# A change to a kernel

A Trainium2 kernel in raw Bass. Each change is traced through the code before it is run; then its result is given, and at the end why.

## The inputs

From the reference program:

~~~python
D_MODEL = 2048
BATCH = 1
SEQ = 256
DEPTH = 1
CHUNK = 64
Q_BLOCK = 128
MLA_HEADS = 8
MLA_Q_LORA = 512
MLA_KV_LORA = 256
MLA_NOPE = 128
MLA_ROPE = 64
MLA_V = 128
ROPE_THETA = 10000.0
FOX_HEADS = 8
FOX_HEAD_DIM = 128
D_FF = 4 * D_MODEL
EPS = 1e-6
OFF_CQ = 0
OFF_CKV = OFF_CQ + MLA_Q_LORA
OFF_KR = OFF_CKV + MLA_KV_LORA
OFF_FQ = OFF_KR + MLA_ROPE
OFF_FK = OFF_FQ + FOX_HEADS * FOX_HEAD_DIM
OFF_FV = OFF_FK + FOX_HEADS * FOX_HEAD_DIM
OFF_FF = OFF_FV + FOX_HEADS * FOX_HEAD_DIM
OFF_G = OFF_FF + FOX_HEADS
D_IN = OFF_G + 2 * D_MODEL
kernel_name = "hybrid_mla_fox_gated_block"
_drawn_inputs = setup_inputs
def setup_inputs(seed: int = 0) -> dict:
    key = jax.random.key(seed)
    ks = jax.random.split(key, 20)
    f32 = jnp.float32
    def w(k, shape, fan_in):
        return jax.random.normal(k, shape, f32) * (fan_in ** -0.5)
    def gain(k, shape):
        return 1.0 + 0.02 * jax.random.normal(k, shape, f32)
    return {
        "x": jax.random.normal(ks[0], (BATCH, SEQ, D_MODEL), f32),
        "attn_norm": gain(ks[1], (DEPTH, D_MODEL)),
        "w_in": w(ks[2], (DEPTH, D_MODEL, D_IN), D_MODEL),
        "fox_f_bias": jax.random.uniform(ks[3], (DEPTH, FOX_HEADS), f32, 1.0, 6.0),
        "q_norm": gain(ks[4], (DEPTH, MLA_Q_LORA)),
        "w_uq": w(ks[5], (DEPTH, MLA_Q_LORA, MLA_HEADS * (MLA_NOPE + MLA_ROPE)), MLA_Q_LORA),
        "kv_norm": gain(ks[6], (DEPTH, MLA_KV_LORA)),
        "w_ukv": w(ks[7], (DEPTH, MLA_KV_LORA, MLA_HEADS * (MLA_NOPE + MLA_V)), MLA_KV_LORA),
        "w_mla_branch": w(ks[8], (DEPTH, MLA_HEADS * MLA_V, D_MODEL), MLA_HEADS * MLA_V),
        "w_fox_branch": w(ks[9], (DEPTH, FOX_HEADS * FOX_HEAD_DIM, D_MODEL), FOX_HEADS * FOX_HEAD_DIM),
        "w_out": w(ks[10], (DEPTH, D_MODEL, D_MODEL), D_MODEL),
        "mlp_norm": gain(ks[11], (DEPTH, D_MODEL)),
        "w_up": w(ks[12], (DEPTH, D_MODEL, D_FF), D_MODEL),
        "w_down": w(ks[13], (DEPTH, D_FF, D_MODEL), D_FF),
        "final_norm": gain(ks[14], (D_MODEL,)),
    }
def setup_inputs(seed=0):
    import zlib
    import numpy as np
    out = dict(_drawn_inputs(seed))
    spreads = {}
    factors = {'attn_norm': 8.0, 'q_norm': 8.0, 'kv_norm': 8.0, 'mlp_norm': 9.471, 'final_norm': 7.739}
    for name, (base, spread) in spreads.items():
        noise = np.random.default_rng([zlib.crc32(name.encode()), seed]).standard_normal(out[name].shape)
        drawn = base * np.exp(spread * noise) if base else spread * noise
        out[name] = __import__('jax').numpy.asarray(drawn.astype(out[name].dtype))
    for name, factor in factors.items():
        out[name] = (out[name] * factor).astype(out[name].dtype)
    return out
~~~

## The kernel

This version passes the check below. Parts that the changes do not touch are left out, as marked.

~~~python
import math
from contextlib import ExitStack
import numpy as np
import concourse.bass as bass
from concourse import mybir
F32 = mybir.dt.float32
F32R = mybir.dt.float32r
ALU = mybir.AluOpType
ACT = mybir.ActivationFunctionType
AX = mybir.AxisListType
P = 128
D = 2048
T = 256
TB = T // P
CHUNK = 64
HEADS = 8
DH = 128
ROPE = 64
Q_LORA, KV_LORA = 512, 256
D_FF = 4 * D
ROPE_THETA = 10000.0
EPS = 1e-6
KT = D // P
KQ, KKV = Q_LORA // P, KV_LORA // P
OFF_CKV = Q_LORA
OFF_KR = OFF_CKV + KV_LORA
OFF_FQ = OFF_KR + ROPE
OFF_FK = OFF_FQ + HEADS * DH
OFF_FV = OFF_FK + HEADS * DH
OFF_FF = OFF_FV + HEADS * DH
OFF_G = OFF_FF + HEADS
SLABS, COLS = 4, 256
UNIT = SLABS * COLS
RING = 4
WARM_UPS = 7
MLP_PARTS = 2
# ... lines 37 to 40 left out
FF = ROPE
class Stage:
    def __init__(self, name, groups, units):
        self.name, self.groups, self.units = name, groups, units
        self.g0 = self.u0 = 0
# ... lines 46 to 67 left out
        s.g0, s.u0 = g, u
# ... lines 69 to 71 left out
STAGES, N_GROUPS, N_UNITS = make_stages()
S = {s.name: s for s in STAGES}
assert N_UNITS % RING == 0
def make_due():
    due = [[] for _ in range(N_UNITS)]
    for s in STAGES:
        lead = RING if s.units > 1 else RING - 1
        for g in range(s.groups):
            last = s.u0 + (g // 2 if s.units == 0.5 else (g + 1) * s.units - 1)
# ... lines 81 to 87 left out
C_SIN = C_COS + T
C_ONE = C_SIN + T
# ... lines 90 to 94 left out
C_COUNT = C_EPS + 1
# ... lines 96 to 106 left out
    for col, keep in ((C_MASK_FOX, p[None, :] <= p[:, None]),
                      (C_MASK_MLA, p[None, :] // CHUNK <= p[:, None] // CHUNK)):
# ... lines 109 to 128 left out
def program(nc, stream, x_t, consts, gains, out_t):
# ... lines 130 to 133 left out
    raw = at("raw", 0, RING, SLABS, COLS)
    hl = at("hl", 16 * kib, RING, SLABS, 2, COLS, dt=F32R)
    H = 48 * kib
    o_fox = at("o_fox", H, HEADS, 2, T, dt=F32R)
    resid = at("resid", H, KT, T)
    o = H + 16 * kib
    cst = at("cst", o, C_COUNT)
# ... lines 141 to 143 left out
    zsum = at("zsum", o + 13 * kib, 2, T)
# ... lines 145 to 149 left out
    assert C_COUNT * 4 <= 8 * kib and G_COUNT * 4 <= 512
    A = o + 25 * kib
# ... lines 152 to 154 left out
    v_mla = at("v_mla", A + 16 * kib, TB, HEADS * DH)
# ... lines 156 to 160 left out
    v_fox = at("v_fox", B + 16 * kib, TB, HEADS * DH)
    cq_hl = at("cq_hl", B + 24 * kib, KQ, 2, T, dt=F32R)
# ... lines 163 to 166 left out
    u_hl = at("u_hl", A, D_FF // P // MLP_PARTS, 2, T, dt=F32R)
    C = B + 32 * kib
    x_in = at("x_in", C, KT, T)
    gate = at("gate", C, 2 * KT, T)
    cq_z = at("cq_z", C, KQ, T)
    ckv_z = at("ckv_z", C + 4 * kib, KKV, T)
    cq_sq = at("cq_sq", C + 6 * kib, KQ, T)
    ckv_sq = at("ckv_sq", C + 10 * kib, KKV, T)
    cq_n = at("cq_n", C + 12 * kib, KQ, T)
    ckv_n = at("ckv_n", C + 16 * kib, KKV, T)
# ... lines 177 to 185 left out
    E = C + 32 * kib
    ckv_hl = at("ckv_hl", E, KKV, 2, T, dt=F32R)
# ... lines 188 to 191 left out
    std_col = at("std_col", E + 14 * kib, 5, TB)
    rstd_col = at("rstd_col", E + 14 * kib + 64, 5, TB)
    sq = at("sq", E + 15 * kib, 2, T)
    sq_sum = at("sq_sum", E + 17 * kib, 2, 2, T)
    assert sbuf0 + E + 21 * kib <= nc.sbuf_usable_end, (sbuf0 + E + 21 * kib, nc.sbuf_usable_end)
    ctx = ExitStack()
    with ctx:
        sem = lambda name: ctx.enter_context(nc.semaphore(name))
        bank = ctx.enter_context(nc.psum_tensor("bank", [P, 8, 512], F32))
        unit_loaded = [sem(f"unit_loaded{i}") for i in range(RING)]
        unit_hi = sem("unit_hi")
        unit_split = sem("unit_split")
        halves_used = sem("halves_used")
        group_low = sem("group_low")
        group_out = sem("group_out")
        consts_in = sem("consts_in")
        x_loaded = [sem(f"x_loaded{i}") for i in range(4)]
        X_LOADED = (32, 16, 16, 16)
        resid_in = sem("resid_in")
        zeroed = sem("zeroed")
# ... lines 212 to 217 stand in the diff
        rstd_col_done = sem("rstd_col_done")
        rstd_spread = sem("rstd_spread")
        rstd_ready = sem("rstd_ready")
        scaled = sem("scaled")
        normed = sem("normed")
        norm_hi = sem("norm_hi")
        norm_split = sem("norm_split")
        rope_ready = sem("rope_ready")
        pair_used = sem("pair_used")
# ... lines 227 to 233 left out
        prob_ready = sem("prob_ready")
        transposed = sem("transposed")
        prob_t_ready = sem("prob_t_ready")
        mixed = sem("mixed")
        o_hi = sem("o_hi")
        o_split = sem("o_split")
        gate_done = sem("gate_done")
        full_ready = sem("full_ready")
        full_hi = sem("full_hi")
# ... lines 243 to 248 stand in the diff
        resid_split = sem("resid_split")
        gain_done = sem("gain_done")
        final_done = sem("final_done")
        stored = sem("stored")
        vec_step = sem("vec_step")
        pool_step = sem("pool_step")
        qr_swapped = sem("qr_swapped")
        block = ctx.enter_context(nc.Block())
        FULL0 = {"y_mla": 0}
        for i in range(MLP_PARTS):
            FULL0[f"up{i}"] = S["y_mla"].groups + i * FF_GROUPS
        X_NORM, Q_NORM, KV_NORM, MLP_NORM, LAST_NORM = range(5)
        NORMED0 = {Q_NORM: 0, KV_NORM: KQ // 2}
        SPLIT0 = {Q_NORM: 0, KV_NORM: KQ}
        RESID0 = {"w_out": 0, "down0": S["w_out"].groups, "down1": 2 * S["w_out"].groups}
        OUT_PIECES = [slice(0, 1), *(slice(k, k + 2) for k in range(1, KT - 1, 2)), slice(KT - 1, KT)]
        FROM_X = ("cq", "ckv", "krff", "fq", "fk", "fv", "gates")
        SHORT0, SHORT_GROUPS = S["uq_nope"].g0, S["y_fox"].g0 - S["uq_nope"].g0
        def run(eng, stage, first, last, body):
            if 2 * stage.units % RING:
                for g in range(first, last):
                    body(g, g)
                return
            if (last - first) % 2:
                body(first, first)
                first += 1
            if last - first == 2:
                body(first, first)
                body(first + 1, first + 1)
            elif last > first:
                with eng.Fori(0, (last - first) // 2) as i:
                    body(i * 2 + first, first)
                    body(i * 2 + (first + 1), first + 1)
        def slots_of(stage, g, j):
            if stage.units == 0.5:
                return [(stage.u0 + g // 2, (stage.u0 + j // 2) % RING)]
            n = stage.units
            return [(g * n + (stage.u0 + k), (stage.u0 + j * n + k) % RING) for k in range(n)]
        def unit_index(stage, g, k):
            return stage.u0 + g // 2 if stage.units == 0.5 else stage.u0 + g * stage.units + k
        LOOP_FROM = {"fk": 2, "gates": 10, "y_mla": 3, "up0": 2}
        def walk(eng, split, take):
            for stage in STAGES:
                def turn(g, j, stage=stage):
                    if stage.units == 0.5 and j % 2:
                        return
                    for k in range(max(1, int(stage.units))):
# ... lines 296 to 298 left out
                first = LOOP_FROM.get(stage.name, 0)
                while first < stage.groups and any(
                        s is not stage for k in range(max(1, int(stage.units)))
                        for s, _ in DUE[unit_index(stage, first, k)]):
                    first += 1
                if stage.name in ("cq", "fq", "y_fox"):
                    first = stage.groups
                last = stage.groups - (2 if stage is STAGES[-1] else 0)
                for g in range(min(first, stage.groups)):
                    turn(g, g)
                if first < last:
                    run(eng, stage, first, last, turn)
                    first = last
                for g in range(first, stage.groups):
# ... lines 313 to 321 stand in the diff
            if 2 <= n < 4:
                pe.wait_ge(o_split, HEADS // 2)
            elif 4 <= n < SHORT_GROUPS:
                pe.wait_ge(group_out, g + (stage.g0 - 3))
            elif stage.g0 + j >= 2:
                pe.wait_ge(group_out, g + (stage.g0 - 1))
        def halves_until(stage, g):
            halves = int(2 * stage.units)
            return g * halves + (int(2 * stage.u0) + halves)
        @block.sync
        def _(sp):
# ... lines 333 to 339 stand in the diff
                    sp.dma_start(raw[:, k], stream[bass.ds(turn * RING + k, 1)].rearrange("a p s c -> p (a s) c"))\
                      .then_inc(unit_loaded[k], 16)
            for i, tiles in enumerate(OUT_PIECES):
                sp.wait_ge(final_done, i + 1)
                sp.dma_start(out_t[:, tiles], final[:, tiles]).then_inc(stored, 16)
            sp.wait_ge(stored, 16 * len(OUT_PIECES))
        @block.gpsimd
        def _(pool):
            nc.gpsimd.memset(k_rope[:], 0.0).then_inc(zeroed, 1)
            for i in range(4):
                x4 = x_in[:, 4 * i:4 * i + 4]
                pool.wait_ge(x_loaded[i], X_LOADED[i])
                nc.gpsimd.tensor_tensor(x_sq[:, i], x4, x4, ALU.mult).then_inc(x_squared, 1)
                if i:
                    pool.wait_ge(x_squared, 2 * i)
                    nc.gpsimd.tensor_tensor(x_sq[:, 0], x_sq[:, 0], x_sq[:, i], ALU.add).then_inc(x_squared, 1)
            pool.wait_ge(x_squared, 7)
            nc.gpsimd.tensor_tensor(x_sq[:, 0, 0:2], x_sq[:, 0, 0:2], x_sq[:, 0, 2:4],
                                    ALU.add).then_inc(squares_ready, 1)
# ... lines 359 to 370 stand in the diff
            for g in range(S["y_fox"].groups):
                gs = slice(KT + 2 * g, KT + 2 * g + 2)
                pool.wait_ge(group_out, S["y_fox"].g0 + g + 1)
                nc.gpsimd.tensor_tensor(gate[:, gs], gate[:, gs], pair_sum[:, g % 2], ALU.mult).then_inc(pair_used, 1)
            pool.wait_ge(halves_used, halves_until(S["y_fox"], S["y_fox"].groups - 1))
            pool.dma_start(resid[:], x_t).then_inc(resid_in, 16)
            done = S["y_fox"].groups
            pool.wait_ge(pair_used, done)
            for g in range(S["y_mla"].groups):
                pool.wait_ge(group_out, S["y_mla"].g0 + g + 1)
                gs = slice(2 * g, 2 * g + 2)
                nc.gpsimd.tensor_tensor(gate[:, gs], gate[:, gs], pair_sum[:, g % 2], ALU.mult).then_inc(pair_used, 1)
# ... lines 383 to 385 left out
                nc.gpsimd.tensor_tensor(full[:, g % 2], gate[:, gs], gate[:, KT + 2 * g:KT + 2 * g + 2],
                                        ALU.add).then_inc(full_ready, 1)
        @block.tensor
        def _(pe):
            def norm_sum(norm, b, tiles):
                if norm == MLP_NORM:
                    pe.wait_ge(resid_summed, S["w_out"].groups)
                else:
                    pe.wait_ge(squares_ready, norm + 1)
                for tb in range(TB):
                    for i, tile in enumerate(tiles):
                        last = nc.tensor.matmul(bank[:, b, T + tb:T + tb + 1], tile[:, tb * P:tb * P + P],
# ... lines 398 to 410 stand in the diff
                for tb in range(TB):
                    last = nc.tensor.transpose(bank[:, b, tb * P:tb * P + P],
# ... lines 413 to 418 stand in the diff
                k = 0
                units = slots_of(stage, g, j)
                for ui, (n, slot) in enumerate(units):
                    pe.wait_ge(unit_split, n + 1)
                    slabs = range(SLABS)
                    if stage.units == 0.5:
# ... lines 425 to 437 stand in the diff
                                                     start=first, stop=False)
# ... lines 439 to 448 stand in the diff
                assert k == k_tiles
            def x_ready(ui):
                pe.wait_ge(x_split, ui + 1)
            def x_ready_then_sum(ui):
# ... lines 453 to 459 stand in the diff
                    spread(Q_NORM, 4)
                    spread(KV_NORM, 5)
            def resid_ready(ui):
                pe.wait_ge(resid_split, 2 * (ui + 1))
                if ui == 3:
                    norm_sum(MLP_NORM, 4, [sq_sum[:, 0, k] for k in range(2)])
            def spread_mlp(ui):
                if ui == 0:
                    spread(MLP_NORM, 4)
            def plain(stage, tile, k_tiles, first=0, last=None, **kw):
                last = stage.groups if last is None else last
                def body(g, j):
                    group(stage, g, j, lambda k: tile[:, k], k_tiles, **kw)
                run(pe, stage, first, last, body)
            def scores(i, branch):
# ... lines 475 to 481 left out
                for hh in range(2):
                    h = 2 * i + hh
                    for qs, ks, c0 in ((slice(0, P), slice(0, P), 0), (slice(P, T), slice(0, T), P)):
                        dst = bank[:, 4 + hh, c0:c0 + ks.stop]
                        if branch == "fox":
                            nc.tensor.matmul(dst, fq[:, h, qs], fk[:, h, ks], start=True, stop=False)
                            last = nc.tensor.matmul(dst, left[:, qs], right[:, hh, ks], start=False, stop=True)
                        else:
                            nc.tensor.matmul(dst, qn[:, h, qs], kn[:, h, ks], start=True, stop=False)
                            last = nc.tensor.matmul(dst, qr[:, i, qs], k_rope[:, hh, ks], start=False, stop=True)
                last.then_inc(scored, 1)
            def transposes(i, branch):
                done = i + 4 * (branch == "mla")
                pe.wait_ge(prob_ready, done + 1)
                if done:
                    pe.wait_ge(o_split, done)
                for hh in range(2):
                    for piece in range(3):
                        last = nc.tensor.transpose(bank[:, 6 + hh, piece * P:piece * P + P],
                                                   prob[:, hh, piece], cst[:, C_IDENT:C_IDENT + P])
                last.then_inc(transposed, 1)
            def mix(i, branch):
                v = v_fox if branch == "fox" else v_mla
                if i == 0 and branch == "fox":
                    pe.wait_ge(scaled, S["fv"].g0 + S["fv"].groups)
                elif i == 0:
                    pe.wait_ge(group_out, S["ukv_v"].g0 + S["ukv_v"].groups)
                pe.wait_ge(prob_t_ready, i + 4 * (branch == "mla") + 1)
                for hh in range(2):
                    cs = slice((2 * i + hh) * DH, (2 * i + hh + 1) * DH)
                    nc.tensor.matmul(bank[:, 6, hh * T:hh * T + T], v[:, 0, cs],
                                     prob_t[:, hh, 0:2].rearrange("p b q -> p (b q)"), start=True, stop=False)
                    last = nc.tensor.matmul(bank[:, 6, hh * T + P:hh * T + T], v[:, 1, cs],
                                            prob_t[:, hh, 2], start=False, stop=True)
                last.then_inc(mixed, 1)
# ... lines 517 to 523 left out
                            scores(g // 2 + 1, branch)
                    else:
                        mix(g // 2, branch)
            pe.wait_ge(zeroed, 1)
            for _ in range(WARM_UPS):
                nc.tensor.matmul(bank[:, 7, 0:T], k_rope[:, 0, 0:P], k_rope[:, 1], start=True, stop=True)
            plain(S["cq"], x_hl, KT, last=1, ready=x_ready)
            plain(S["cq"], x_hl, KT, first=1, ready=x_ready_then_sum)
            plain(S["ckv"], x_hl, KT)
# ... lines 533 to 540 stand in the diff
            plain(S["fv"], x_hl, KT, values=True)
            pe.wait_ge(scaled, S["fk"].g0 + S["fk"].groups)
            attend(S["gates"], x_hl, KT, "fox")
            plain(S["gates"], x_hl, KT, first=8)
            pe.wait_ge(norm_split, KQ + KKV)
            plain(S["uq_nope"], cq_hl, KQ)
            plain(S["uq_rope"], cq_hl, KQ)
            plain(S["ukv_k"], ckv_hl, KKV)
            plain(S["ukv_v"], ckv_hl, KKV, values=True)
            pe.wait_ge(group_out, S["ukv_v"].g0 + 1)
            pe.wait_ge(o_split, HEADS // 2)
            attend(S["y_fox"], o_fox, HEADS, "mla")
            def mla_ready(ui):
                pe.wait_ge(o_split, HEADS // 2 + 2 * (ui + 1))
            plain(S["y_mla"], o_mla, HEADS, ready=mla_ready)
            def merged_ready(ui):
                pe.wait_ge(full_split, 2 * (ui + 1))
            plain(S["w_out"], m_hl, KT, ready=merged_ready)
            for i in range(MLP_PARTS):
                up = S[f"up{i}"]
                if i == 0:
                    plain(up, hn_hl, KT, last=1, ready=resid_ready)
                    plain(up, hn_hl, KT, first=1, last=2, ready=spread_mlp)
                    plain(up, hn_hl, KT, first=2)
                else:
                    plain(up, hn_hl, KT)
                def hidden_ready(ui, base=FULL0[f"up{i}"]):
                    pe.wait_ge(full_split, base + 2 * (ui + 1))
                plain(S[f"down{i}"], u_hl, D_FF // P // MLP_PARTS, ready=hidden_ready)
            last_norm_sum()
            spread(LAST_NORM, 5)
        @block.scalar
        def _(act):
            def unit_to_hi(n, slot):
                act.wait_ge(unit_loaded[slot], (n - slot) * (16 // RING) + 16)
                if not isinstance(n, int) or n >= RING:
                    units_free(n)
                nc.scalar.activation(hl[:, slot, :, 0], raw[:, slot], ACT.Copy).then_inc(unit_hi, 1)
            def units_free(n):
                act.wait_ge(halves_used, n * 2 - 2 * (RING - 1))
            def low_half(stage, g, j):
                b0 = pair_of(stage, j)
                act.wait_ge(halves_used, halves_until(stage, g))
                if stage.g0 + j >= 2:
                    act.wait_ge(group_out, g + (stage.g0 - 1))
                scale = {"fq": FOX_SCALE, "uq_nope": MLA_SCALE, "uq_rope": MLA_SCALE}.get(stage.name, 1.0)
                n = 1 if stage.name == "krff" else 2
                nc.scalar.activation(part[:, (stage.g0 + j) % 2, 0:n], bank[:, b0:b0 + n, T:], ACT.Copy,
                                     scale=scale).then_inc(group_low, 1)
            def root(norm, b, d):
                act.wait_ge(squares_summed, norm + 1)
                sums = bank[:, 6:8, 0] if norm == LAST_NORM else bank[:, b, T:T + TB]
                nc.scalar.activation(std_col[:, norm], sums, ACT.Sqrt, scale=1.0 / d,
                                     bias=cst[:, C_EPS:C_EPS + 1]).then_inc(std_done, 1)
            def square_resid(stage, g):
                act.wait_ge(resid_done, g + (RESID0[stage.name] + 1))
                nc.scalar.activation(sq[:], resid[:, bass.ds(2 * g, 2)], ACT.Square).then_inc(resid_squared, 1)
            def resid_gain(g, dst, gcol, done):
                for b in range(2):
                    nc.scalar.activation(dst(bass.ds(2 * g + b, 1)), resid[:, bass.ds(2 * g + b, 1)], ACT.Copy,
                                         scale=gain[:, bass.ds(2 * g + (gcol + b), 1)]).then_inc(done, 1)
            def norm_his(norm, kt, src, dst, gcol):
                for k in range(kt):
                    if k % 2 == 0:
                        act.wait_ge(normed, NORMED0[norm] + k // 2 + 1)
                    nc.scalar.activation(dst[:, k, 0], src[:, k], ACT.Copy,
# ... lines 607 to 610 left out
            def exps(i):
                act.wait_ge(max_ready, i + 1)
                for hh in range(2):
                    for q, piece in ((0, slice(0, 1)), (1, slice(1, 3))):
# ... lines 615 to 618 left out
            def prob_t_copy(i):
                act.wait_ge(transposed, i + 1)
                nc.scalar.activation(prob_t[:], bank[:, 6:8, 0:3 * P].rearrange("p b (k q) -> p b k q", k=3),
                                     ACT.Copy).then_inc(prob_t_ready, 1)
            def out_hi(i):
# ... lines 624 to 626 left out
                nc.scalar.activation(dst[:, h:h + 2, 0], bank[:, 6].rearrange("p (h t) -> p h t", h=2),
# ... lines 628 to 637 left out
            def value_hi(stage, g, j, dst):
                f = g + FULL0[stage.name]
                if stage.name != "y_mla":
                    act.wait_ge(relu_ready, f + (1 - FULL0["up0"]))
                    nc.scalar.activation(full[:, j % 2], relu[:], ACT.Square).then_inc(full_ready, 1)
# ... lines 643 to 645 left out
            def split(stage, g, j, k):
                if stage.name == "cq" and g == 0:
                    act.wait_ge(x_loaded[k], X_LOADED[k])
                    for i in range(4 * k, 4 * k + 4):
                        nc.scalar.activation(x_hl[:, i, 0], x_in[:, i], ACT.Copy,
                                             scale=gain[:, G_ATTN + i:G_ATTN + i + 1]).then_inc(x_hi, 1)
                elif stage.name == "cq" and k == 3:
                    act.wait_ge(consts_in, 16)
                    root(X_NORM, 4, D)
# ... lines 655 to 668 stand in the diff
                elif name == "fq" and g == 1:
                    norm_his(Q_NORM, KQ, cq_n, cq_hl, G_Q)
                elif name == "fq" and g == 2:
                    norm_his(KV_NORM, KKV, ckv_n, ckv_hl, G_KV)
                elif name == "fk" and g == 0:
                    act.wait_ge(ff_abs, 1)
                    nc.scalar.activation(ff_c[FF:], ff_b[FF:], ACT.Exp, scale=-1.0).then_inc(ff_exp, 1)
                    act.wait_ge(ff_exp, 1)
                    nc.scalar.activation(ff_b[FF:], ff_c[FF:], ACT.Ln,
                                         bias=cst[FF:, C_ONE:C_ONE + 1]).then_inc(ff_ln, 1)
                elif name == "fv" and j == stage.groups - 1:
# ... lines 680 to 682 left out
                elif name == "gates":
                    act.wait_ge(scaled, g + stage.g0)
# ... lines 685 to 687 left out
                elif name == "uq_nope" and g == 0:
                    act.wait_ge(scaled, S["gates"].g0 + S["gates"].groups)
                    sigmoids(S["gates"].groups - 1)
                elif name == "ukv_v" and g == stage.groups - 1:
# ... lines 692 to 694 left out
                elif name == "y_mla":
                    if j:
                        value_hi(stage, g - 1, j - 1, m_hl)
                    if j == stage.groups - 1:
                        value_hi(stage, g, j, m_hl)
                elif name == "w_out":
                    square_resid(stage, g)
                    resid_gain(g, lambda k: hn_hl[:, k, 0], G_MLP, resid_hi)
                elif name.startswith("up"):
                    value_hi(stage, g, j, u_hl)
                elif name == "down1":
# ... lines 706 to 712 stand in the diff
        @block.vector
        def _(dve):
            steps = [0]
            def then_wait(ins):
                steps[0] += 1
                ins.then_inc(vec_step, 1)
                dve.wait_ge(vec_step, steps[0])
            def unit_to_lo(n, slot):
                dve.wait_ge(unit_hi, n + 1)
                nc.vector.tensor_tensor(hl[:, slot, :, 1], raw[:, slot], hl[:, slot, :, 0].bitcast(F32),
                                        ALU.subtract).then_inc(unit_split, 1)
            def high_half(stage, g, j):
                b0 = pair_of(stage, j)
                dve.wait_ge(group_low, g + (stage.g0 + 1))
                low, name = part[:, (stage.g0 + j) % 2], stage.name
                merging = {"y_fox": 0, "y_mla": S["y_fox"].groups}.get(name)
                if merging is not None and merging + j >= 2:
                    dve.wait_ge(pair_used, g + (merging - 1))
                two = bass.ds(2 * g, 2)
                dst = {"cq": lambda: cq_z[:, two], "ckv": lambda: ckv_z[:, two],
                       "krff": lambda: kr_z[:], "fq": lambda: fq[:, two], "fk": lambda: fk[:, two],
                       "fv": lambda: v_fox[:, :, bass.ds(COLS * g, COLS)], "gates": lambda: gate[:, two],
                       "uq_nope": lambda: qn[:, two], "uq_rope": lambda: qr_z[:, g],
                       "ukv_k": lambda: kn[:, two],
                       "ukv_v": lambda: v_mla[:, :, bass.ds(COLS * g, COLS)]}.get(name, lambda: zsum[:] if merging is None else pair_sum[:, j % 2])()
                high, total = bank[:, b0:b0 + 2, 0:T], zsum[:]
                if name == "krff":
                    high, low, total = bank[:, b0, 0:T], low[:, 0], zsum[:, 0]
# ... lines 741 to 743 left out
                if name in ("fq", "uq_nope", "uq_rope"):
                    scale = FOX_SCALE if name == "fq" else MLA_SCALE
                    ins = nc.vector.scalar_tensor_tensor(dst, high, scale, low, ALU.mult, ALU.add)
                else:
                    ins = nc.vector.tensor_tensor(dst, high, low, ALU.add)
                ins.then_inc(group_out, 1)
# ... lines 750 to 752 left out
                if name == "fv":
                    for tb in range(TB):
                        ins = nc.vector.tensor_scalar(v_fox[:, tb, bass.ds(COLS * g, COLS)], zsum[:, tb],
                                                      rstd_col[:, X_NORM, tb:tb + 1], None, ALU.mult)
                elif name == "krff":
                    ins = nc.vector.tensor_tensor(final_dst, total, rstd[:, X_NORM], ALU.mult)
                else:
                    ins = nc.vector.tensor_tensor(final_dst, total, rstd_both(X_NORM), ALU.mult)
                ins.then_inc(scaled, 1)
                dve.wait_ge(scaled, g + (stage.g0 + 1))
# ... lines 763 to 767 left out
            def take_rstd(norm):
                dve.wait_ge(rstd_spread, norm + 1)
                nc.vector.tensor_copy(rstd[:, norm], bank[:, 5 if norm == KV_NORM else 4, 0:T])\
                  .then_inc(rstd_ready, 1)
                dve.wait_ge(rstd_ready, norm + 1)
            def summed(stage, g):
                dve.wait_ge(group_out, g + (stage.g0 + 1))
            def norm(norm, kt, src, tmp, dst, gcol):
                take_rstd(norm)
                for j in range(kt // 2):
                    nc.vector.tensor_tensor(tmp[:, 2 * j:2 * j + 2], src[:, 2 * j:2 * j + 2], rstd_both(norm),
                                            ALU.mult).then_inc(normed, 1)
                dve.wait_ge(normed, NORMED0[norm] + kt // 2)
                for k in range(kt):
                    dve.wait_ge(norm_hi, SPLIT0[norm] + k + 1)
                    nc.vector.scalar_tensor_tensor(dst[:, k, 1], tmp[:, k], gain[:, gcol + k:gcol + k + 1],
                                                   dst[:, k, 0].bitcast(F32), ALU.mult,
                                                   ALU.subtract).then_inc(norm_split, 1)
            def sum_resid_squares(stage, g, i):
                n = g + (RESID0[stage.name] - (i * S["down0"].groups) + 1)
                dve.wait_ge(resid_squared, n)
                nc.vector.tensor_tensor(sq_sum[:, i], sq_sum[:, i], sq[:], ALU.add).then_inc(resid_summed, 1)
                dve.wait_ge(resid_summed, n)
# ... lines 791 to 794 left out
            def rotate_keys():
                r = slice(0, ROPE)
                then_wait(swap_halves(kr_swap, kr_z, ROPE))
                then_wait(nc.vector.tensor_tensor(kr_swap[r], kr_swap[r], cst[r, C_SIN:C_SIN + T], ALU.mult))
                then_wait(nc.vector.tensor_tensor(kr_z[r], kr_z[r], cst[r, C_COS:C_COS + T], ALU.mult))
                then_wait(nc.vector.tensor_tensor(k_rope[r, 0], kr_z[r], kr_swap[r], ALU.add))
                nc.vector.tensor_copy(k_rope[ROPE:, 1], k_rope[r, 0]).then_inc(rope_ready, 1)
            def forget_logits():
                f = slice(FF, P)
                then_wait(nc.vector.tensor_scalar(ff_a[f], kr_z[f], gain[f, G_FBIAS:G_FBIAS + 1], None, ALU.add))
                then_wait(nc.vector.scalar_tensor_tensor(ff_b[f], ff_a[f], -1.0, ff_a[f], ALU.mult, ALU.max))
                nc.vector.tensor_scalar(ff_a[f], ff_a[f], 0.0, None, ALU.min).then_inc(ff_abs, 1)
                dve.wait_ge(ff_abs, 1)
            def forget_sums():
                f = slice(FF, P)
                dve.wait_ge(ff_ln, 1)
                then_wait(nc.vector.tensor_tensor(ff_a[f], ff_a[f], ff_b[f], ALU.subtract))
                then_wait(nc.vector.tensor_tensor_scan(ff_c[f], cst[f, C_ONE:C_ONE + 1].broadcast_to([P - FF, T]), ff_a[f], 0.0,
                                                       ALU.mult, ALU.add))
                then_wait(nc.vector.tensor_copy(ff_hi[f], ff_c[f]))
                hi = ff_hi[f].bitcast(F32)
                nc.vector.tensor_tensor(ff_b[f], ff_c[f], hi, ALU.subtract)
                then_wait(nc.vector.tensor_scalar(ff_a[f], hi, cst[f, C_PART:C_PART + 1], None, ALU.mult))
                then_wait(nc.vector.scalar_tensor_tensor(ff_c[f], ff_b[f], cst[f, C_PART + 1:C_PART + 2], ff_a[f],
                                                         ALU.mult, ALU.add))
                then_wait(nc.vector.tensor_scalar(left[f], ff_c[f], cst[f, C_LEFT:C_LEFT + 1],
                                                  cst[f, C_LEFT + 1:C_LEFT + 2], ALU.mult, ALU.add))
            def bias_factor(i):
                f = slice(FF, P)
                if i:
                    dve.wait_ge(scored, i)
                for hh in range(2):
                    h = 2 * i + hh
                    ins = nc.vector.tensor_scalar(right[f, hh], ff_c[f], cst[f, C_RIGHT_M + h:C_RIGHT_M + h + 1],
                                                  cst[f, C_RIGHT_N + h:C_RIGHT_N + h + 1], ALU.mult, ALU.add)
                ins.then_inc(bias_ready, 1)
            def maxima(i):
                dve.wait_ge(scored, i + 1)
                c = C_MASK_FOX if i < 4 else C_MASK_MLA
                mask = cst[:, c:c + 3 * P].unsqueeze(1).broadcast_to([P, 2, 3 * P])
                then_wait(nc.vector.tensor_tensor(prob[:].rearrange("p h k q -> p h (k q)"), bank[:, 4:6, 0:3 * P],
                                                  mask, ALU.add))
                nc.vector.tensor_reduce(cols[:, 0, 0:2], prob[:, :, 0], AX.X, ALU.max)
                then_wait(nc.vector.tensor_reduce(cols[:, 0, 2:4], prob[:, :, 1:3].rearrange("p h k q -> p h (k q)"),
                                                  AX.X, ALU.max))
                nc.vector.tensor_scalar(cols[:, 1], cols[:, 0], -1.0, None, ALU.mult).then_inc(max_ready, 1)
                if i < 3:
                    bias_factor(i + 1)
            def normalize(i):
                dve.wait_ge(exp_done, 4 * (i + 1))
                then_wait(nc.vector.reciprocal(cols[:, 3], cols[:, 2]))
                for hh in range(2):
                    for q, piece in ((0, slice(0, 1)), (1, slice(1, 3))):
                        c = 2 * q + hh
                        ins = nc.vector.tensor_scalar(prob[:, hh, piece], prob[:, hh, piece],
                                                      cols[:, 3, c:c + 1], None, ALU.mult)
                ins.then_inc(prob_ready, 1)
            def out_lo(i):
# ... lines 853 to 855 left out
                nc.vector.tensor_tensor(dst[:, h:h + 2, 1], bank[:, 6].rearrange("p (h t) -> p h t", h=2),
                                        dst[:, h:h + 2, 0].bitcast(F32), ALU.subtract).then_inc(o_split, 1)
# ... lines 858 to 876 left out
            def add_resid(stage, g):
                summed(stage, g)
                two = bass.ds(2 * g, 2)
                nc.vector.tensor_tensor(resid[:, two], resid[:, two], zsum[:], ALU.add).then_inc(resid_done, 1)
                dve.wait_ge(resid_done, g + (RESID0[stage.name] + 1))
                if stage.name == "w_out":
                    for b in range(2):
                        one = bass.ds(2 * g + b, 1)
                        dve.wait_ge(resid_hi, g * 2 + (b + 1))
                        ins = nc.vector.scalar_tensor_tensor(
                            hn_hl[:, one, 1], resid[:, one], gain[:, bass.ds(2 * g + (G_MLP + b), 1)],
                            hn_hl[:, one, 0].bitcast(F32), ALU.mult, ALU.subtract)
                    ins.then_inc(resid_split, 1)
                    sum_resid_squares(stage, g, 0)
                elif stage.name == "down1":
# ... lines 892 to 903 stand in the diff
                nc.vector.scalar_tensor_tensor(relu[:], zsum[:], 0.0, rstd_both(MLP_NORM), ALU.max,
                                               ALU.mult).then_inc(relu_ready, 1)
                dve.wait_ge(relu_ready, f + (1 - FULL0["up0"]))
                value_lo(stage, g, j, u_hl)
            def split(stage, g, j, k):
                if stage.name == "cq" and g == 0:
                    for i in range(4 * k, 4 * k + 4):
                        dve.wait_ge(x_hi, i + 1)
                        ins = nc.vector.scalar_tensor_tensor(
                            x_hl[:, i, 1], x_in[:, i], gain[:, G_ATTN + i:G_ATTN + i + 1],
                            x_hl[:, i, 0].bitcast(F32), ALU.mult, ALU.subtract)
                    ins.then_inc(x_split, 1)
                elif stage.name == "cq" and k == 3:
# ... lines 917 to 920 left out
            def take(stage, g, j):
                name = stage.name
                if name == "cq" and g == 0:
                    take_rstd(X_NORM)
                elif name == "w_out" and j == 0:
                    dve.wait_ge(resid_in, 16)
                if stage is STAGES[-1] and j == stage.groups - 1:
# ... lines 928 to 930 left out
                if name == "krff":
                    dve.wait_ge(consts_in, 16)
                    dve.wait_ge(zeroed, 4)
                    rotate_keys()
                elif name == "fq" and g == 0:
                    reciprocal_rms(Q_NORM)
                    reciprocal_rms(KV_NORM)
                elif name == "fq" and g == 1:
                    norm(Q_NORM, KQ, cq_z, cq_n, cq_hl, G_Q)
                elif name == "fq" and g == 2:
                    norm(KV_NORM, KKV, ckv_z, ckv_n, ckv_hl, G_KV)
# ... lines 942 to 946 left out
                elif name == "fv" and j == stage.groups - 1:
# ... lines 948 to 952 left out
                elif name == "ukv_v" and g == stage.groups - 1:
# ... lines 954 to 956 left out
                elif name == "y_mla":
                    if j:
                        value_lo(stage, g - 1, j - 1, m_hl)
                    if j == stage.groups - 1:
                        value_lo(stage, g, j, m_hl)
                elif name in RESID0:
# ... lines 963 to 970 left out
            for tiles in OUT_PIECES:
                dve.wait_ge(gain_done, tiles.stop)
                n = tiles.stop - tiles.start
                nc.vector.tensor_tensor(final[:, tiles], final_gain[:, tiles],
                                        bank[:, 5, 0:T].unsqueeze(1).broadcast_to([P, n, T]),
                                        ALU.mult).then_inc(final_done, 1)
def pack_stream(w_in, w_uq, w_ukv, w_mla_branch, w_fox_branch, w_out, w_up, w_down):
    stream = np.empty((N_UNITS, P, SLABS, COLS), w_in.dtype)
    at = [0]
    def columns(w, k_first=0, k_count=None):
        k_count = w.shape[0] // P if k_count is None else k_count
        w = w[k_first * P:(k_first + k_count) * P]
        groups = w.shape[1] // COLS
        units = (k_count // SLABS) * groups
# ... lines 985 to 987 left out
    def half_units(w):
        v = w.reshape(2, P, w.shape[1] // COLS // 2, 2, COLS)
        units = w.shape[1] // COLS // 2
# ... lines 991 to 994 left out
    narrow = np.concatenate([w_in[:, OFF_KR:OFF_FQ]] + (P - FF) // HEADS * [w_in[:, OFF_FF:OFF_G]], axis=1)
# ... lines 996 to 998 left out
    for first in (OFF_FQ, OFF_FK, OFF_FV):
# ... lines 1000 to 1025 left out
    for col, g in ((G_ATTN, a(attn_norm)[0]), (G_Q, a(q_norm)[0]), (G_KV, a(kv_norm)[0]),
                   (G_MLP, a(mlp_norm)[0]), (G_FINAL, a(final_norm))):
# ... lines 1028 to 1038 left out
~~~

## The check

Each version is built for the chip and then run in the instruction-level simulator with its race detector on. The run must end, and the outputs must be finite and agree with the reference within bounds. A version can fail by a data race, a semaphore race, a deadlock, NaN or inf, wrong values, a read of memory that it has not written, or a refusal by the build. The simulator fills memory that was never written with NaN and refuses most reads of bytes that still belong to an earlier tile.

## Change 1, to the kernel above

~~~diff
--- before.py
+++ after.py
@@ -212,6 +212,7 @@
         x_hi = sem("x_hi")
         x_split = sem("x_split")
         x_squared = sem("x_squared")
+        qkv_squared = sem("qkv_squared")
         squares_ready = sem("squares_ready")
         squares_summed = sem("squares_summed")
         std_done = sem("std_done")
@@ -243,6 +244,7 @@
         full_split = sem("full_split")
         relu_ready = sem("relu_ready")
         resid_done = sem("resid_done")
+        last_done = sem("last_done")
         resid_squared = sem("resid_squared")
         resid_summed = sem("resid_summed")
         resid_hi = sem("resid_hi")
@@ -313,9 +315,19 @@
                     turn(g, g)
         def pair_of(stage, j):
             n = stage.g0 + j - SHORT0
-            if 0 <= n < SHORT_GROUPS:
+            if 0 <= n < 4:
+                return (4, 6, 0, 2)[n]
+            if 4 <= n < SHORT_GROUPS:
                 return 2 * (n % 4)
             return 2 * ((stage.g0 + j) % 2)
+        def wait_for_banks(pe, stage, g, j):
+            n = stage.g0 + j - SHORT0
+            if 0 <= n < 2:
+                pe.wait_ge(o_split, HEADS // 2)
+            elif n in (2, 3) or 6 <= n < SHORT_GROUPS:
+                pe.wait_ge(group_out, g + (stage.g0 - 3))
+            elif stage.g0 + j >= 2:
+                pe.wait_ge(group_out, g + (stage.g0 - 1))
         assert pair_of(S['ukv_v'], 0) == 4
         def wait_for_banks(pe, stage, g, j):
             n = stage.g0 + j - SHORT0
@@ -333,7 +345,6 @@
             for n in range(RING):
                 sp.dma_start(x_in[:, 4 * n:4 * n + 4], x_t[:, 4 * n:4 * n + 4]).then_inc(x_loaded[n], 16)
                 sp.dma_start(raw[:, n], stream[n]).then_inc(unit_loaded[n], 16)
-            sp.dma_start(cst[:], consts).then_inc(consts_in, 16)
             with sp.Fori(1, N_UNITS // RING) as turn:
                 for k in range(RING):
                     sp.wait_ge(unit_split, turn * RING + (k + 1 - RING))
@@ -359,12 +370,18 @@
             nc.gpsimd.memset(sq_sum[:], 0.0).then_inc(zeroed, 1)
             nc.gpsimd.memset(left[:].bitcast(F32), 0.0).then_inc(zeroed, 1)
             nc.gpsimd.memset(right[:].bitcast(F32), 0.0).then_inc(zeroed, 1)
+            pool.wait_ge(qkv_squared, 1)
+            nc.gpsimd.tensor_tensor(cq_sq[:, 0:2], cq_sq[:, 0:2], cq_sq[:, 2:4], ALU.add).then_inc(pool_step, 1)
+            pool.wait_ge(pool_step, 1)
+            nc.gpsimd.tensor_tensor(cq_sq[:, 0], cq_sq[:, 0], cq_sq[:, 1], ALU.add).then_inc(squares_ready, 1)
+            pool.wait_ge(qkv_squared, 2)
+            nc.gpsimd.tensor_tensor(ckv_sq[:, 0], ckv_sq[:, 0], ckv_sq[:, 1], ALU.add).then_inc(squares_ready, 1)
             for g in range(2):
                 pool.wait_ge(qr_swapped, g + 1)
                 table = lambda c: cst[:, c:c + T].unsqueeze(1).broadcast_to([P, 2, T])
                 nc.gpsimd.tensor_tensor(qr_swap[:, g], qr_swap[:, g], table(C_SIN), ALU.mult).then_inc(pool_step, 1)
                 nc.gpsimd.tensor_tensor(qr_z[:, g], qr_z[:, g], table(C_COS), ALU.mult).then_inc(pool_step, 1)
-                pool.wait_ge(pool_step, 2 * (g + 1))
+                pool.wait_ge(pool_step, 2 * (g + 1) + 1)
                 nc.gpsimd.tensor_tensor(qr[:, 2 * g:2 * g + 2], qr_z[:, g], qr_swap[:, g],
                                         ALU.add).then_inc(rope_ready, 1)
             pool.wait_ge(gate_done, S["gates"].groups)
@@ -398,13 +415,12 @@
                                                 cst[:, C_ONE:C_ONE + 1], start=i == 0, stop=i == len(tiles) - 1)
                 last.then_inc(squares_summed, 1)
             def last_norm_sum():
-                for src, n in ((sq_sum[:, 1], 1), (sq, 0)):
-                    pe.wait_ge(resid_summed, 2 * S["w_out"].groups - n)
-                    for i in range(2):
-                        for tb in range(TB):
-                            last = nc.tensor.matmul(bank[:, 6 + tb, 0:1], src[:, i, tb * P:tb * P + P],
-                                                    cst[:, C_ONE:C_ONE + 1], start=n == 1 and i == 0,
-                                                    stop=n == 0 and i == 1)
+                tiles = [sq_sum[:, 1, 0], sq_sum[:, 1, 1], sq[:, 0], sq[:, 1]]
+                for i, tile in enumerate(tiles):
+                    pe.wait_ge(resid_summed, 2 * S["w_out"].groups - 1 + max(0, i - 1))
+                    for tb in range(TB):
+                        last = nc.tensor.matmul(bank[:, 6 + tb, 0:1], tile[:, tb * P:tb * P + P],
+                                                cst[:, C_ONE:C_ONE + 1], start=i == 0, stop=i == len(tiles) - 1)
                 last.then_inc(squares_summed, 1)
             def spread(norm, b):
                 pe.wait_ge(rstd_col_done, norm + 1)
@@ -413,6 +429,10 @@
                                                rstd_col[:, norm, tb:tb + 1].broadcast_to([P, P]),
                                                cst[:, C_IDENT:C_IDENT + P])
                 last.then_inc(rstd_spread, 1)
+            def product(ps, slot, s, col, x, first, end):
+                nc.tensor.matmul(ps, hl[:, slot, s, 0, col:col + P], x.rearrange("p h t -> p (h t)"),
+                                 start=first, stop=False)
+                return nc.tensor.matmul(ps[:, T:], hl[:, slot, s, 1, col:col + P], x[:, 0], start=False, stop=end)
             def group(stage, g, j, moving, k_tiles, values=False, narrow=False, ready=None):
                 b0 = pair_of(stage, j)
                 wait_for_banks(pe, stage, g, j)
@@ -425,13 +445,19 @@
                         slabs = range(2 * (j % 2), 2 * (j % 2) + 2)
                     if ready is not None:
                         ready(ui)
+                    if stage is STAGES[-1] and j == stage.groups - 1 and ui == len(units) - 1:
+                        for b in range(2):
+                            for s in slabs:
+                                last = product(bank[:, b0 + b], slot, s, P * b, moving(k + s), False, s == SLABS - 1)
+                            last.then_inc(halves_used, 1)
+                        k += SLABS
+                        continue
                     for s in slabs:
                         for sub in range(2 if narrow else 1):
                             x = moving(k)
                             first, end = k == 0, k == k_tiles - 1
                             for b in range(1 if narrow else 2):
                                 ps = bank[:, b0 + b]
-                                at_ = P * (sub if narrow else b)
                                 if values:
                                     tok = slice(b * P, b * P + P)
                                     nc.tensor.matmul(ps, x[:, 0, tok], hl[:, slot, s].rearrange("p h c -> p (h c)"),
@@ -439,10 +465,7 @@
                                     last = nc.tensor.matmul(ps[:, T:], x[:, 1, tok], hl[:, slot, s, 0],
                                                             start=False, stop=end)
                                 else:
-                                    nc.tensor.matmul(ps, hl[:, slot, s, 0, at_:at_ + P],
-                                                     x.rearrange("p h t -> p (h t)"), start=first, stop=False)
-                                    last = nc.tensor.matmul(ps[:, T:], hl[:, slot, s, 1, at_:at_ + P], x[:, 0],
-                                                            start=False, stop=end)
+                                    last = product(ps, slot, s, P * (sub if narrow else b), x, first, end)
                             k += 1
                         if s % 2:
                             last.then_inc(halves_used, 1)
@@ -453,7 +476,7 @@
                 if ui == 1:
                     pe.wait_ge(consts_in, 16)
                     norm_sum(X_NORM, 4, [x_sq[:, 0, k] for k in range(2)])
-                elif ui == 3:
+                elif ui == 2:
                     spread(X_NORM, 4)
             def spread_q_kv(ui):
                 if ui == 3:
@@ -533,8 +556,8 @@
             plain(S["krff"], x_hl, KT, narrow=True)
             plain(S["fq"], x_hl, KT, last=1)
             pe.wait_ge(rstd_ready, X_NORM + 1)
-            norm_sum(Q_NORM, 4, [cq_sq[:, k] for k in range(KQ)])
-            norm_sum(KV_NORM, 5, [ckv_sq[:, k] for k in range(KKV)])
+            norm_sum(Q_NORM, 4, [cq_sq[:, 0]])
+            norm_sum(KV_NORM, 5, [ckv_sq[:, 0]])
             plain(S["fq"], x_hl, KT, first=1, last=2, ready=spread_q_kv)
             plain(S["fq"], x_hl, KT, first=2)
             plain(S["fk"], x_hl, KT)
@@ -655,14 +678,16 @@
                 elif stage.name == "up0" and j == 1 and k == 2:
                     root(MLP_NORM, 4, D)
                 unit_to_hi(*slots_of(stage, g, j)[k])
+                if stage.name == "cq" and g == 0 and k == 3:
+                    act.dma_start(cst[:], consts).then_inc(consts_in, 16)
             def take(stage, g, j):
                 name = stage.name
                 if stage is not STAGES[-1] or j < stage.groups - 1:
                     low_half(stage, g, j)
                 if name == "ckv":
                     act.wait_ge(scaled, S["krff"].g0)
-                    nc.scalar.activation(cq_sq[:], cq_z[:], ACT.Square).then_inc(squares_ready, 1)
-                    nc.scalar.activation(ckv_sq[:], ckv_z[:], ACT.Square).then_inc(squares_ready, 1)
+                    nc.scalar.activation(cq_sq[:], cq_z[:], ACT.Square).then_inc(qkv_squared, 1)
+                    nc.scalar.activation(ckv_sq[:], ckv_z[:], ACT.Square).then_inc(qkv_squared, 1)
                 elif name == "fq" and g == 0:
                     root(Q_NORM, 4, Q_LORA)
                     root(KV_NORM, 5, KV_LORA)
@@ -706,7 +731,7 @@
                     if j < stage.groups - 1:
                         square_resid(stage, g)
                     else:
-                        act.wait_ge(resid_done, RESID0[name] + g + 1)
+                        act.wait_ge(last_done, 2)
                     resid_gain(g, lambda k: final_gain[:, k], G_FINAL, gain_done)
             walk(act, split, take)
             root(LAST_NORM, 4, D)
@@ -892,12 +917,14 @@
                     sum_resid_squares(stage, g, 1)
             def last_resid(stage, g):
                 b0 = pair_of(stage, g)
-                two = slice(2 * g, 2 * g + 2)
-                dve.wait_ge(halves_used, halves_until(stage, g))
-                then_wait(nc.vector.tensor_tensor(zsum[:], bank[:, b0:b0 + 2, 0:T], resid[:, two], ALU.add))
-                nc.vector.tensor_tensor(resid[:, two], zsum[:], bank[:, b0:b0 + 2, T:], ALU.add).then_inc(resid_done, 1)
-                dve.wait_ge(resid_done, RESID0[stage.name] + g + 1)
-                nc.vector.tensor_tensor(sq[:], resid[:, two], resid[:, two], ALU.mult).then_inc(resid_summed, 1)
+                for b in range(2):
+                    k = 2 * g + b
+                    dve.wait_ge(halves_used, 2 * N_UNITS - 1 + b)
+                    then_wait(nc.vector.tensor_tensor(zsum[:, b], bank[:, b0 + b, 0:T], resid[:, k], ALU.add))
+                    nc.vector.tensor_tensor(resid[:, k], zsum[:, b], bank[:, b0 + b, T:],
+                                            ALU.add).then_inc(last_done, 1)
+                    dve.wait_ge(last_done, b + 1)
+                    nc.vector.tensor_tensor(sq[:, b], resid[:, k], resid[:, k], ALU.mult).then_inc(resid_summed, 1)
             def hidden(stage, g, j):
                 summed(stage, g)
                 f = g + FULL0[stage.name]
~~~

### Trace

1. The diff, in order.
 - New semaphores `qkv_squared` and `last_done`.
 - `pair_of`: the first four short groups now get banks (4, 6, 0, 2). A `wait_for_banks` is added above the assert, and an unchanged `def wait_for_banks` follows the assert.
 - SP loses the `cst` load. ACT gets it after `unit_to_hi` of cq group 0, k=3.
 - GpSimd folds `cq_sq` and `ckv_sq`, and its `pool_step` wait rises by 1.
 - `last_norm_sum` loops over four tiles. `product` is factored out, with a bank-by-bank branch for the last unit.
 - `spread(X_NORM, 4)` moves from ui 3 to ui 2. The Q/KV `norm_sum` takes one tile each. ACT squares now raise `qkv_squared`.
 - `last_resid` goes by bank and raises `last_done`; ACT waits for 2.

2. Does the constant load still precede its readers? ACT queues it after unit 3's high half, and PE's first printed read, in cq group 1, is behind `pe.wait_ge(consts_in, 16)`. ACT's `root(X_NORM, ...)` comes after its own `act.wait_ge(consts_in, 16)`, and `rotate_keys` has a wait too. One DMA adds 16, so the wait means that all data landed. The load needs nothing from later PE work. Closed.

3. Could `spread(X_NORM, 4)` at ui 2 wait for itself? PE does `norm_sum` at unit 5, then waits for `rstd_col_done` before unit 6's products. ACT's `root(X_NORM, 4, D)` is in the split of unit 7, before that unit's `unit_to_hi`. Units 4 to 6 ask for `halves_used` of at most 6, met after unit 2. The DVE side at k=3 is left out, but its place is the same. No cycle shows in the printed lines.

4. Do the GpSimd folds count right? `qkv_squared` goes 1, then 2, from ACT in order. The first fold raises `pool_step` to 1 and waits for 1; the second reads only after that. `squares_ready` is 1 from `x_sq`, then 2 and 3, as `squares_ready, norm + 1` expects. The rope loop adds 2 per turn: totals 3 and 5, and the wait `2 * (g + 1) + 1` gives 3 and 5. Operands are SBUF only, which matters because the Trainium skill says in its PSUM page that GpSimd cannot access PSUM. Sums in columns 0 of both tiles are what PE reads. Closed.

5. Which `wait_for_banks` is in force? Python rebinds a name at each `def`. The added one is followed by `assert pair_of(S['ukv_v'], 0) == 4` and by the context line `def wait_for_banks(pe, stage, g, j):` whose body has `if 2 <= n < 4: pe.wait_ge(o_split, HEADS // 2)` and `elif 4 <= n < SHORT_GROUPS: pe.wait_ge(group_out, g + (stage.g0 - 3))`. The later one wins. So new banks run with old waits.

6. Group numbers from the widths: cq 2, ckv 1, krff 1, fq 4, fk 4, fv 4, gates 16, so SHORT0 = 32. uq_nope has 4 groups (32 to 35), uq_rope 2 (36, 37), ukv_k 4, ukv_v 4; SHORT_GROUPS = 14. ukv_v group 0 is n=10, and 2*(10%4) = 4, so the assert holds.

7. Trips under the old waits.
 - n=0, banks 4-5: falls to the last branch, `group_out >= 31`. Does this cover the fox attention in those banks? gates groups up to 14 are then summed by DVE, but the takes that hold the attention steps are left out, so this stays open here.
 - n=1, banks 6-7: `group_out >= 32`, so all gates are done.
 - n=2, banks 0-1, last used by group 30: the wait is only `o_split`, but PE already passed `group_out >= 31` at n=0. Closed.
 - n=3, banks 2-3, group 31: covered by 32 at n=1. Closed.
 - n=4 (uq_rope g=0, g0=36): banks 2*(4%4) = 0-1, last used by n=2, group 34. The wait is `group_out >= 33`, which shows only groups 0 to 32 summed. Group 34 needs 35.
 - n=5: banks 2-3, last used by n=3, group 35, needs 36; the wait gives 34.
 - n=6: banks 4-5, last used by n=0; wait 35. Fine.

8. Does something else order n=4's products after group 34's reads? PE also waits for `unit_split` of its unit, u0+4. KQ is 4, so each short group has one unit. `lead = RING if s.units > 1 else RING - 1` gives 3, so the take of n=2, whose last unit is u0+2, is tied to unit u0+5 (the placing lines 81-87 are left out). DVE and ACT therefore prepare unit u0+4 before that take. ACT's `units_free` for u0+4 asks for `halves_used` of units up to u0 only. So PE may start n=4 with `start=first` in banks 0-1 while ACT's `low_half` and DVE's `high_half` of group 34 are still to read them. Nothing orders them. The Trainium skill's PSUM page says a matmul with the first flag overwrites, and that engines meeting in one bank and quadrant collide.

9. Does the last-unit branch take effect? It tests `j == stage.groups - 1`. down1 has 32 k-tiles, 8 units, so `2 * stage.units % RING` is 16 % 4 = 0 and `run(pe, ...)` goes through `eng.Fori(0, 4)` with `body(i * 2 + first, first)` and `first + 1`: j is only 0 or 1, while groups is 2048/256 = 8. The branch never runs on PE. The ordinary path raises `halves_used` after s=1 and s=3, both banks interleaved.

10. DVE's `last_resid` waits `2 * N_UNITS - 1 + b`. For b=0 that is 2N-1, reached after s=1 of the last unit. Bank b0 then still gets the products of s=2 and s=3, while DVE reads `bank[:, b0 + b, 0:T]`. That is a second unordered pair, far later than step 8. For b=1 the wait is 2N and holds.

11. The remaining places. `last_done` reaches 2 from DVE alone, matching ACT's wait. `last_norm_sum` waits at 15, 15, 16 and 17 for the four tiles: 8 w_out sums, 7 down1 sums, then two from `last_resid`. Its two accumulations sit in different banks, 6 and 7. Closed.

12. Ranking: the first fault met is step 8's write of banks 0-1 over group 34 (and banks 2-3 over group 35), where the dead new definition would have asked for 35 and 36. Step 10 is another of the same class at the end. No count leads to a hang, and no operand looks illegal. A data race in PSUM is expected.

Verdict before the run: it fails with a data race (chance of passing: 3 in 100).

### Result

The version failed with a data race.

~~~text
PsumBankConflict: PSUM bank conflict (core 0): Activation READ(bank) and the earlier PE WRITE(bank) both use PSUM bank 0, partitions 0-31, and nothing orders them: the earlier instruction is PE instruction #2175 and engine Activation is only synchronized with PE instructions through #2157.
Prior Instruction I-2068 :  PE Matmult out=[dt.float32@bank_set+256:[[4096, 128], [1, 256]]] in=[dt.float32r@cq_hl_72_set:[[2048, 128], [1, 256]], dt.float32r@hl_50_set+4352:[[8192, 128], [1, 128]]] start_tensor_calc=False stop_tensor_calc=False tile_size=(128, 128) tile_position=(0, 0) 
Current Instruction I-4702 : ACT Activation wait:S[group_out]>=33 out=[dt.float32@part_56_set:[[1024, 128], [1, 512]]] in=[dt.float32@bank_set+256:[[4096, 128], [512, 2], [1, 256]], 0, 0.07216878364870323, 0] func=ActivationFunctionType.Copy  update:S[group_low]++1
~~~

## Trying a fix

Steps 5 to 8: PE #2175 writes bank 0 while Activation, ordered only through #2157 and waiting `group_out` >= 33, reads group 34. Deleting the later `wait_for_banks` supplies 35 and 36. Steps 9 and 10: PE must run `down1`'s last group outside its loop.

~~~diff
--- before.py
+++ after.py
@@ -330,12 +330,4 @@
                 pe.wait_ge(group_out, g + (stage.g0 - 1))
         assert pair_of(S['ukv_v'], 0) == 4
-        def wait_for_banks(pe, stage, g, j):
-            n = stage.g0 + j - SHORT0
-            if 2 <= n < 4:
-                pe.wait_ge(o_split, HEADS // 2)
-            elif 4 <= n < SHORT_GROUPS:
-                pe.wait_ge(group_out, g + (stage.g0 - 3))
-            elif stage.g0 + j >= 2:
-                pe.wait_ge(group_out, g + (stage.g0 - 1))
         def halves_until(stage, g):
             halves = int(2 * stage.units)
@@ -590,5 +582,8 @@
                 def hidden_ready(ui, base=FULL0[f"up{i}"]):
                     pe.wait_ge(full_split, base + 2 * (ui + 1))
-                plain(S[f"down{i}"], u_hl, D_FF // P // MLP_PARTS, ready=hidden_ready)
+                down = S[f"down{i}"]
+                looped = down.groups - (down is STAGES[-1])
+                plain(down, u_hl, D_FF // P // MLP_PARTS, last=looped, ready=hidden_ready)
+                plain(down, u_hl, D_FF // P // MLP_PARTS, first=looped, ready=hidden_ready)
             last_norm_sum()
             spread(LAST_NORM, 5)
~~~

Groups 36 and 37 now wait until groups 34 and 35 are summed, and banks 4 to 7 wait for `o_split`. For `down1`, PE runs group 0, three loop turns of two, then group 7 with `j` equal to 7, so count `2 * N_UNITS - 1` means its first bank is complete. The total of `halves_used` stays the same. The left-out attention takes and the moved `X_NORM` spread remain a moderate risk; a pass is likely. Chance of passing: 86 in 100.

The patched version passed the check.

The pass confirms that the two edits together leave no race the check can see; neither hunk ran alone, and the patched version was not run on a chip. It cures both faults: the change's own waits now guard its bank map, and its bank-by-bank branch now runs. It gives up no part of the change, only one turn-pair of PE's `down1` loop, which becomes two separate bodies.

## Why change 1 failed

Two engines' accesses to one PSUM bank and quadrant must be ordered, by the message and the Trainium skill's PSUM page. By that page a collision returns wrong data with status 1004, so the result on a chip could be wrong too (not run).

Before the change, n=4 reused n=0's banks, and the old wait covered that group.

For the last unit, a count covers only what PE issued before it: the old `last_resid` waited for the whole group.

The trace in hindsight. Steps 5 and 7 decided the first fault: the later `def` wins, and its wait falls two groups short for n=4 and n=5.

Step 8 is false in "each short group has one unit": the `ukv_k` and `ukv_v` groups have KKV = 2 tiles, half a unit each; only the `uq` groups have one. The verdict does not depend on it. Step 8's tie to unit u0+5 rested on left-out lines.

Step 7's open doubt about banks 4-5 at n=0 is not the fault that the failing run reports, and PE had passed n=0 by then. In the patched version n=0 waits for `o_split`, and that version passed.

Steps 9 and 10 name a second fault that the failing run did not reach. The patched version mends it along with the first, so no run shows it alone; by the code, PE's last `down1` group now has j = 7 and takes the branch.

To carry over. When a change remaps PSUM banks and redefines the wait that guards them, check which definition is bound last, then recompute for each reused bank whether the bound wait covers its previous group. When a branch tests a loop position, check that the loop ever passes that value.
